# A change to a kernel

A Trainium2 kernel in Tile for eight cores. Each change is traced through the code before it is run; then its result is given, and at the end why.

## The inputs

From the reference program:

~~~python
D_MODEL = 2048
BATCH = 1
SEQ = 256
DEPTH = 2
N_DIFF_HEADS = 4
DIFF_HEAD_DIM = 128
DIFF_V_DIM = 2 * DIFF_HEAD_DIM
N_DIFF_MAPS = 2 * N_DIFF_HEADS
Q_BLOCK = 128
N_RET_HEADS = 4
RET_KEY_DIM = 256
RET_V_DIM = 256
RET_CHUNK = 128
ROPE_BASE = 10000.0
NUM_BUCKETS = 32
MAX_DISTANCE = 128
POOL_WINDOWS = (2, 4, 8, 16)
N_POOL_GROUPS = 4
POOL_GROUP_DIM = D_MODEL // N_POOL_GROUPS
D_FF = 5632
CONV_WIDTH = 3
EPS = 1e-6
NEG_INF = -1e30
DIFF_QK_WIDTH = N_DIFF_HEADS * 2 * DIFF_HEAD_DIM
DIFF_V_WIDTH = N_DIFF_HEADS * DIFF_V_DIM
RET_QK_WIDTH = N_RET_HEADS * RET_KEY_DIM
RET_V_WIDTH = N_RET_HEADS * RET_V_DIM
IN_SPLITS = (DIFF_QK_WIDTH, DIFF_QK_WIDTH, DIFF_V_WIDTH,
             RET_QK_WIDTH, RET_QK_WIDTH, RET_V_WIDTH, RET_V_WIDTH)
IN_WIDTH = sum(IN_SPLITS)
MIX_WIDTH = DIFF_V_WIDTH + RET_V_WIDTH
N_PAR_LAYERS = (DEPTH + 1) // 2
N_POOL_LAYERS = DEPTH // 2
kernel_name = "hybrid_diffattn_retention_pool_convffn"
_drawn_inputs = setup_float32
def setup_float32(seed: int = 0) -> dict:
    key = jax.random.key(0)
    ks = jax.random.split(key, 20)
    f32 = jnp.float32
    nrm = lambda k, shape, s: jax.random.normal(k, shape, f32) * s
    return {
        "x": nrm(ks[0], (BATCH, SEQ, D_MODEL), 1.0),
        "rel_bias": nrm(ks[1], (NUM_BUCKETS, N_DIFF_MAPS), 0.5),
        "mix_norm": 1.0 + nrm(ks[2], (DEPTH, D_MODEL), 0.02),
        "ffn_norm": 1.0 + nrm(ks[3], (DEPTH, D_MODEL), 0.02),
        "final_norm": 1.0 + nrm(ks[4], (D_MODEL,), 0.02),
        "w_in": nrm(ks[5], (N_PAR_LAYERS, D_MODEL, IN_WIDTH), D_MODEL ** -0.5),
        "w_out": nrm(ks[6], (N_PAR_LAYERS, MIX_WIDTH, D_MODEL), MIX_WIDTH ** -0.5),
        "lam_q1": nrm(ks[7], (N_PAR_LAYERS, DIFF_HEAD_DIM), 0.1),
        "lam_k1": nrm(ks[8], (N_PAR_LAYERS, DIFF_HEAD_DIM), 0.1),
        "lam_q2": nrm(ks[9], (N_PAR_LAYERS, DIFF_HEAD_DIM), 0.1),
        "lam_k2": nrm(ks[10], (N_PAR_LAYERS, DIFF_HEAD_DIM), 0.1),
        "diff_subln": 1.0 + nrm(ks[11], (N_PAR_LAYERS, DIFF_V_DIM), 0.02),
        "pool_w": nrm(ks[12], (N_POOL_LAYERS, N_POOL_GROUPS, POOL_GROUP_DIM, POOL_GROUP_DIM), POOL_GROUP_DIM ** -0.5),
        "pool_scale": 1.0 + nrm(ks[13], (N_POOL_LAYERS, D_MODEL), 0.02),
        "w_up": nrm(ks[14], (DEPTH, D_MODEL, 2 * D_FF), D_MODEL ** -0.5),
        "conv_w": nrm(ks[15], (DEPTH, CONV_WIDTH, 2 * D_FF), CONV_WIDTH ** -0.5),
        "conv_b": nrm(ks[16], (DEPTH, 2 * D_FF), 0.01),
        "w_down": nrm(ks[17], (DEPTH, D_FF, D_MODEL), D_FF ** -0.5),
    }
def setup_float32(seed=0):
    import zlib
    import numpy as np
    out = dict(_drawn_inputs(seed))
    spreads = {}
    factors = {'ffn_norm': 3.319,
     'final_norm': 2.865,
     'lam_k1': 3.146,
     'lam_q2': 3.07,
     'diff_subln': 5.341,
     'pool_scale': 4.934,
     'conv_b': 6.905}
    for name, (base, spread) in spreads.items():
        noise = np.random.default_rng([zlib.crc32(name.encode()), seed]).standard_normal(out[name].shape)
        drawn = base * np.exp(spread * noise) if base else spread * noise
        out[name] = __import__('jax').numpy.asarray(drawn.astype(out[name].dtype))
    for name, factor in factors.items():
        out[name] = (out[name] * factor).astype(out[name].dtype)
    return out
def setup_inputs():
    return {k: jnp.asarray(v).astype(jnp.bfloat16) for k, v in setup_float32(0).items()}
~~~

## The kernel

This version passes the check below.

~~~python
import math
import ml_dtypes
import numpy as np
import concourse.bass as bass
import concourse.tile as tile
from concourse import mybir
C8 = ("core_a", "core_b", "hbm")
GROUPS = [list(range(8))]
BF = mybir.dt.bfloat16
F32 = mybir.dt.float32
ALU = mybir.AluOpType
ACT = mybir.ActivationFunctionType
AX = mybir.AxisListType
ET = mybir.EngineType
D = 2048
KB = 16
FPC = 704
DFF = 5632
EPS = 1e-6
LAM_INIT = 0.8 - 0.6 * math.exp(-0.3 * 0)
WINDOWS = (2, 4, 8, 16)
def input_shard_spec():
    return {
        "rel_bias": (None, ("core_b", "hbm")),
        "w_out": (None, None, C8),
        "w_down": (None, None, C8),
        "pool_w": (None, ("core_a", "core_b"), None, "hbm"),
        "pool_scale": (None, C8),
        "ffn_norm": (None, C8),
        "final_norm": (C8,),
    }
def _bf(a):
    return np.ascontiguousarray(np.asarray(a, np.float32).astype(ml_dtypes.bfloat16))
def _bucket(dist):
    if dist < 16:
        return dist
    large = 16 + int(np.float32(np.log(np.float32(dist / 16.0))) / np.float32(math.log(8.0)) * np.float32(16))
    return min(large, 31)
def _consts():
    tok = np.arange(128)
    ident = np.eye(128)
    flip = np.eye(128)[::-1]
    cb = np.concatenate([ident, flip], axis=1)
    pb = np.zeros((128, 4, 3, 128))
    for g, w in enumerate(WINDOWS):
        for half in range(2):
            t = np.arange(128) + 128 * half
            cnt = np.minimum(t + 1.0, float(w))
            src = np.arange(128)[:, None] + 128 * half
            m = ((src <= t[None, :]) & (src > t[None, :] - w)) / cnt[None, :]
            m = m - (src == t[None, :])
            pb[:, g, half, :] = m
            if half == 1:
                srcp = np.arange(128)[:, None]
                pb[:, g, 2, :] = ((srcp > t[None, :] - w)) / cnt[None, :]
    oh = np.zeros((32, 384))
    mask = np.zeros((2, 384))
    for t in range(384):
        dist = 255 - t
        if dist >= 0:
            oh[_bucket(dist), t] = 1.0
        else:
            mask[:, t] = -1e30
    pos = np.arange(256, dtype=np.float32)
    inv = (1.0 / (np.float32(10000.0) ** np.linspace(0.0, 1.0, 128, dtype=np.float32))).astype(np.float32)
    ang = (inv[:, None] * pos[None, :]).astype(np.float32)
    rope = np.concatenate([np.cos(ang), np.sin(ang)], axis=1).astype(np.float32)
    dec = np.zeros((128, 8, 2, 128), np.float64)
    j = np.arange(128)[:, None]
    i = np.arange(128)[None, :]
    for c in range(8):
        lg = math.log(1.0 - 2.0 ** (-5.0 - (c % 4)))
        dec[:, c, 0, :] = np.where(i >= j, np.exp(np.maximum(i - j, 0) * lg), 0.0) / 16.0
        dec[:, c, 1, :] = np.exp((128 + i - j) * lg) / 16.0
    return dict(cb=_bf(cb), pb=_bf(pb.reshape(128, -1)), oh=_bf(oh), mask=mask.astype(np.float32),
                rope=rope, dec=dec.reshape(128, -1).astype(np.float32))
def kernel(tc: tile.TileContext, ins: dict, outs: list) -> None:
    nc = tc.nc
    pid = nc.partition_id()
    C = {k: nc.inline_tensor(v, name="cst_" + k) for k, v in _consts().items()}
    with (
        tc.sbuf_pool(name="wp", bufs=1) as wp,
        tc.sbuf_pool(name="cp", bufs=1) as cp,
        tc.sbuf_pool(name="ap", bufs=1) as ap,
        tc.psum_pool(name="ps", bufs=1) as ps,
        tc.tile_pool(name="dram", bufs=1, space=bass.MemoryType.DRAM) as dp,
    ):
        with tc.manual_schedule():
            _emit(tc, nc, pid, C, ins, outs, wp, cp, ap, ps, dp)
def _emit(tc, nc, pid, C, ins, outs, wp, cp, ap, ps, dp):
    V, A, G, PE, SP = nc.vector, nc.scalar, nc.gpsimd, nc.tensor, nc.sync
    early = tc.sbuf_pool(name="ep", bufs=1)
    ep = early.__enter__()
    turn = [0]
    def acc(name, shape=(128, 512), dt=F32):
        turn[0] += 1
        return ps.tile(list(shape), dt, name=name, tag=f"acc{turn[0] % 4}", bufs=1)
    def ups(name):
        return ps.tile([128, 2, 256], F32, name=name, tag="u", bufs=2)
    def tps(name, shape=(128, 512), dt=F32):
        return ps.tile(list(shape), dt, name=name, tag="t", bufs=2)
    xb = [[ap.tile([128, 8, 258], BF, name=f"x{t}_{i}") for i in range(2)] for t in range(2)]
    CUT = (0, 3, 5, 6)
    ra = [[ap.tile([128, 8, (CUT[i + 1] - CUT[i]) * 128], BF, name=f"ra{t}_{i}") for i in range(3)] for t in range(2)]
    wd0 = [wp.tile([128, n, 256], BF, name=f"wd0_{q}") for q, n in enumerate((20, 20, 8))]
    x0 = [wd0[0][:, 8 * t:8 * t + 8, :].rearrange("p a b -> p (a b)") for t in range(2)]
    junk = [wd0[1][:, 4 * i:4 * i + 4, :].rearrange("p a b -> p (a b)") for i in range(2)]
    shared = [b for p in xb + ra for b in p]
    ctx = tc.collective(replica_groups=GROUPS, shared_outs=[b[:] for b in shared], sems=23)
    cx = ctx.__enter__()
    sem = list(cx.sems)
    plan = [3, 5, 8, 10, 0, 0, 2, 1, 3, 0, 0, 5, 7, 11, 0]
    rest = []
    def exch(buf, src, by):
        s = sem.pop(0)
        inc = cx.remote_dma_broadcast_einops(buf, src, remote_sem=s, repeat="R p f -> S p R f")
        cx.wait_inc(s, inc, acquire=[buf])
        n = plan.pop(0) if plan else 0
        if n:
            hold.append(by)
        for f in rest[:n]:
            f()
        del rest[:n]
    wis = [wp.tile([128, 4 * 1408], BF, name=f"wi{q}", tag="wa", bufs=8) for q in range(4)]
    tails = [w[:, 5120:5632] for w in wis]
    wzt = cp.tile([128, 512], BF, name="wzt")
    wz = wzt[:]
    V.memset(wz, 0.0)
    scr = [wd0[2][0:8].rearrange("p a b -> p (a b)"), wd0[1][0:32, 8:12, :].rearrange("p a b -> p (a b)")]
    loads, hold = [], []
    mhalf = cp.tile([128, 1], F32, name="mhalf")
    V.memset(mhalf[:], -0.5)
    def wload(out, in_, ahead=800000):
        d = SP.dma_start(out=out, in_=in_)
        if hold:
            tc.add_manual_dep(d.ins, hold.pop().ins.name,
                              mybir.DependencyInfo(mybir.DependencyClass.Sync, mybir.DependencyReason.DATA),
                              reason="behind an exchange")
        size = 2
        for n in out.shape:
            size *= n
        held = 0
        for prev, n in reversed(loads):
            if held >= ahead:
                tc.add_manual_dep(d.ins, prev.ins.name,
                                  mybir.DependencyInfo(mybir.DependencyClass.Sync, mybir.DependencyReason.DATA),
                                  reason="limits the loads queued ahead of an exchange")
                break
            held += n
        loads.append((d, size))
        return d
    def load_x(t, a, b, eng=SP):
        for c in range(a, b):
            eng.dma_start(out=x0[t][:, c * 1024:(c + 1) * 1024],
                         in_=ins["x"][0, t * 128:(t + 1) * 128, c * 1024:(c + 1) * 1024])
    cb = cp.tile([128, 256], BF, name="cb")
    gn0 = ep.tile([18, 128], BF, name="gn0")
    load_x(0, 0, 2)
    A.dma_start(out=cb[:], in_=C["cb"][:, :])
    A.dma_start(out=gn0[0:16, :], in_=ins["mix_norm"][0, :].rearrange("(k d) -> k d", d=128))
    A.dma_start(out=gn0[16:18, :], in_=ins["diff_subln"][0, :].rearrange("(k d) -> k d", d=128))
    ident, flip = cb[:, 0:128], cb[:, 128:256]
    tl = cp.tile([128, 1], F32, name="tl")
    A.activation(tl[:], mhalf[:], ACT.Exp)
    oh = scr[1][0:32, 0:384]
    A.dma_start(out=oh, in_=C["oh"][:, :])
    rb = ep.tile([32, 2], BF, name="rb")
    A.dma_start(out=rb[:], in_=ins["rel_bias"][:, :])
    f2 = [ep.tile([128, 2, 256], F32, name=f"f2{t}") for t in range(2)]
    mk = f2[1][0:2].rearrange("p a b -> p (a b)")[:, 0:384]
    A.dma_start(out=mk, in_=C["mask"][:, :])
    cw = scr[0][0:8, 0:1408]
    lamv = tails[1][0:1, :].rearrange("p (a b) -> p a b", a=4)
    for n, nm in enumerate(("lam_q1", "lam_k1", "lam_q2", "lam_k2")):
        G.dma_start(out=lamv[:, n, :], in_=ins[nm][0:1, :])
    rope = ep.tile([128, 2, 256], F32, name="rope")
    xo2 = cp.tile([128, 2, 256], BF, name="xo2")
    xo = [xo2[:, t, :] for t in range(2)]
    gt = cp.tile([128, 5, 256], BF, name="gt")
    dec = ep.tile([128, 2, 128], F32, name="dec")
    def load_small():
        A.dma_start(out=dec[:], in_=C["dec"][:, bass.ds(pid * 256, 256)].rearrange("p (s t) -> p s t", s=2))
        for src, r0, r1 in ((ins["conv_w"][:, :, :].rearrange("l t f -> (l t) f"), 0, 6), (ins["conv_b"][:, :], 6, 8)):
            A.dma_start(out=cw[r0:r1, :].rearrange("r (s f) -> r s f", s=2), in_=src.rearrange("r (s f) -> r s f", s=2)[:, :, bass.ds(pid * FPC, FPC)])
    grow = wd0[1][0:1, 12:17, :]
    for n, src in enumerate((ins["ffn_norm"][0:1, :], ins["mix_norm"][1:2, bass.ds(pid * 256, 256)], ins["ffn_norm"][1:2, :],
                             ins["final_norm"][:].rearrange("(a d) -> a d", a=1), ins["pool_scale"][0:1, :])):
        G.dma_start(out=grow[:, n, :], in_=src)
    def gains(a, b):
        p = ps.tile([128, b - a, 256], F32, name=f"gain{a}", tag="u", bufs=2)
        PE.matmul(p[:], ones_bf[0:1, :], grow[:, a:b, :], start=True, stop=True)
        A.activation(gt[:, a:b, :], p[:], ACT.Copy)
    wi, wo = [], []
    for q in range(4):
        w = wis[q]
        v = w[:, 0:4096].rearrange("p (k s c) -> p k s c", k=4, s=4)
        for k in range(4):
            src = ins["w_in"][0, (4 * q + k) * 128:(4 * q + k + 1) * 128, :].rearrange("p (s c) -> p s c", c=1024)
            src = src[:, bass.ds((pid // 4) * 3, 4), bass.ds((pid % 4) * 256, 256)]
            SP.dma_start(out=v[:, k], in_=src)
            if (q, k) in ((0, 2), (1, 0)):
                load_x(1, q, q + 1)
        wi.append(v)
        wo.append(w[:, 4096:5120].rearrange("p (k c) -> p k c", k=4))
    SP.dma_start(out=rope[:], in_=C["rope"][:, :].rearrange("p (s t) -> p s t", s=2))
    ones = cp.tile([128, 128], F32, name="ones")
    V.memset(ones[:], 1.0)
    ones_bf = cp.tile([128, 128], BF, name="ones_bf")
    V.memset(ones_bf[:], 1.0)
    warm = ups("warm")
    for i in range(5):
        PE.matmul(warm[:].rearrange("p a b -> p (a b)"), wz[:, 0:128], wz, start=True, stop=True)
    def mul_g(eng, out, in_, g, n):
        if eng is V:
            V.tensor_tensor(out=out, in0=in_, in1=g.unsqueeze(2).to_broadcast([128, g.shape[1], n]), op=ALU.mult)
        else:
            for k in range(g.shape[1]):
                A.activation(out[:, k, :], in_[:, k, :], ACT.Copy, scale=g[:, k:k + 1])
    def rstd_col(name, parts, eps, p=128):
        r = cp.tile([128, 1], F32, name=name + "_r")
        s = parts[0]
        if len(parts) == 2:
            s = cp.tile([128, 1], F32, name=name + "_s")
            V.tensor_scalar(out=s[:], in0=parts[0], scalar1=parts[1], scalar2=eps, op0=ALU.add, op1=ALU.add)
            s = s[:]
        G.tensor_tensor(out=r[:], in0=s, in1=mhalf[:], op=ALU.pow)
        return r
    RB = {}
    def row_rstd(l, t, x):
        name = f"rs{l}{t}"
        s2 = cp.tile([128, 2], F32, name=name + "_ss")
        ja, jv = junk
        V.scalar_tensor_tensor(out=jv, in0=x[:, 1024:2048], scalar=1.0 / D, in1=x[:, 1024:2048], op0=ALU.mult, op1=ALU.mult, accum_out=s2[:, 1:2])
        A.activation(ja, x[:, 0:1024], ACT.Square, scale=D ** -0.5, accum_out=s2[:, 0:1])
        r = rstd_col(name, [s2[:, 0:1], s2[:, 1:2]], EPS)
        dg = ep.tile([128, 128], F32, name=name + "_dg", tag="dg", bufs=2)
        V.tensor_scalar(out=dg[:], in0=ident, scalar1=r[:], scalar2=None, op0=ALU.mult)
        return r, dg
    def row_bcast(l, t, dg):
        if l not in RB:
            RB[l] = ep.tile([128, 256], F32, name=f"RB{l}")
        p = tps(f"rbp{l}{t}", (128, 128))
        PE.matmul(p[:, :], ones[:], dg[:], start=True, stop=True)
        A.activation(RB[l][:, t * 128:(t + 1) * 128], p[:], ACT.Copy)
    hT = {}
    def transpose_in(l, t, x, g, q, eng, pool):
        if l not in hT:
            hT[l] = [ap.tile([128, 4, 256], BF, name=f"hT{l}_{i}", tag=f"hT{i}", bufs=2) for i in range(4)]
        tp = pool(f"tr{l}{t}{q}")
        for k in range(4):
            kb = 4 * q + k
            PE.transpose(tp[:, k, :], x[:, kb * 128:(kb + 1) * 128], ident)
        mul_g(eng, hT[l][q][:, :, t * 128:(t + 1) * 128], tp[:], g[:, 4 * q:4 * q + 4], 128)
    def tp_t(name):
        return tps(name, (128, 4, 128), BF)
    def tp_u(name):
        return ps.tile([128, 4, 128], BF, name=name, tag="u", bufs=2)
    def tp_a(name):
        return acc(name, (128, 4, 128), BF)
    gps = tps("gps", (128, 18), BF)
    PE.transpose(gps[:, :], gn0[:, :], ident[0:18, 0:18])
    gcol = cp.tile([128, 18], F32, name="gcol")
    V.tensor_copy(gcol[:], gps[:, :])
    g_mix0, g_sub = gcol[:, 0:16], gcol[:, 16:18]
    for q in range(4):
        transpose_in(-1, 0, x0[0], g_mix0, q, V if q < 3 else A, tp_t if q < 2 else tp_u)
    PA = [acc(f"PA{i}") for i in range(2)]
    PB = [acc(f"PB{i}") for i in range(2)]
    pqk, pgv = {}, {}
    for t, P in enumerate((PA, PB)):
        pqk[t] = P[0][:].rearrange("p (s m c) -> p s m c", s=2, m=2)
        pgv[t] = P[1][:]
    def proj(t, kb, parts=(0, 1)):
        w = wi[kb // 4][:, kb % 4]
        h = hT[-1][kb // 4][:, kb % 4, t * 128:(t + 1) * 128]
        st, sp = kb == 0, kb == 15
        if 0 in parts:
            for s in range(2):
                for m in range(2):
                    PE.matmul(pqk[t][:, s, m, :], w[:, s, m * 128:(m + 1) * 128], h, start=st and s == 0 and m == 0, stop=sp, skip_group_check=True)
        if 1 in parts:
            for m in range(2):
                PE.matmul(pgv[t][:, m * 128:(m + 1) * 128], w[:, 3, m * 128:(m + 1) * 128], h, start=st and m == 0, stop=sp, skip_group_check=True)
            PE.matmul(pgv[t][:, 256:512], h, w[:, 2, :], start=False, stop=sp, skip_group_check=True)
    nlam = cp.tile([128, 1], F32, name="nlam")
    def lambda_col():
        lj = cp.tile([1, 128], F32, name="lj")
        ls = cp.tile([1, 5], F32, name="ls")
        for n in range(2):
            V.scalar_tensor_tensor(out=lj[:], in0=lamv[:, 2 * n, :], scalar=1.0, in1=lamv[:, 2 * n + 1, :], op0=ALU.mult, op1=ALU.mult, accum_out=ls[:, n:n + 1])
        A.activation(ls[:, 2:4], ls[:, 0:2], ACT.Exp)
        V.tensor_scalar(out=ls[:, 4:5], in0=ls[:, 3:4], scalar1=ls[:, 2:3], scalar2=LAM_INIT, op0=ALU.subtract, op1=ALU.subtract)
        return ls[:, 4:5]
    def lambda_bcast(v):
        p = tps("lamp", (128, 1))
        PE.matmul(p[:, :], ones[0:1, :], v, start=True, stop=True)
        V.tensor_copy(nlam[:], p[:, :])
    bd = [None]
    def bias_row():
        bps = ps.tile([2, 384], F32, name="bps", tag="t", bufs=2)
        PE.matmul(bps[:, :], rb[:, :], oh, start=True, stop=True)
        bv = scr[1][0:2, 512:896]
        V.tensor_tensor(out=bv, in0=bps[:, :], in1=mk, op=ALU.add)
        bd[0] = dp.tile([2, 384], BF, name="bd")
        A.dma_start(out=bd[0][:], in_=bv)
    rx = [None, None]
    dgx = [None, None]
    for kb in range(16):
        proj(0, kb)
        if kb == 3:
            bias_row()
            nl = lambda_col()
        if kb == 2:
            rx[0], dgx[0] = row_rstd(-1, 0, x0[0])
        if kb == 5:
            row_bcast(-1, 0, dgx[0])
        if 6 <= kb <= 9:
            transpose_in(-1, 1, x0[1], g_mix0, kb - 6, V if kb % 2 == 0 else A, tp_t)
        if kb == 12:
            lambda_bcast(nl)
        if kb == 10:
            rx[1], dgx[1] = row_rstd(-1, 1, x0[1])
        if kb == 13:
            load_small()
            for c in range(2):
                G.tensor_copy(out=xo2[:, c, :], in_=x0[c][:, bass.ds(pid * 256, 256)])
        if kb == 3:
            gains(0, 2)
        if 9 <= kb <= 11:
            proj(1, kb - 9)
    TB = tails[2].rearrange("p (a b) -> p a b", a=2)
    bda = bd[0][:]
    SP.dma_start(out=TB, in_=bass.AP(bda.tensor, bda.offset, [[1, 128], [384, 2], [1, 256]]))
    wu, wd = [], []
    def up_tiles(l):
        tiles = [wp.tile([128, 4 * 1408], BF, name=f"wu{l}_{q}", tag="wa", bufs=8) for q in range(4)]
        tiles = [w[:].rearrange("p (k c) -> p k c", k=4) for w in tiles]
        wu.append(tiles)
    def load_up(l, a=0, b=20, ahead=800000):
        pieces = [(q, p) for p in ((768, 384, DFF), (0, 384, 0), (1152, 256, DFF + 384), (384, 320, 384), (704, 64, DFF + 640)) for q in range(4)]
        for q, (dst, n, off) in pieces[a:b]:
            src = ins["w_up"][l, q * 512:(q + 1) * 512, :].rearrange("(k p) c -> p k c", p=128)
            wload(wu[l][q][:, :, dst:dst + n], src[:, :, bass.ds(pid * FPC + off, n)], ahead)
    def down_tiles(l):
        if l == 0:
            wd.append([wd0[0][:], wd0[1][:], wd0[2][:, 0:4, :]])
        else:
            tiles = [wp.tile([128, 4 * 1408], BF, name=f"wd{l}_{q}", tag="wa", bufs=8) for q in range(3)]
            wd.append([w[:, 0:n * 256].rearrange("p (k c) -> p k c", k=n) for w, n in zip(tiles, (20, 20, 4))])
    def load_down(l, a=0, b=9):
        src = ins["w_down"][l, :, :]
        for r in range(a, b):
            if r < 8:
                wload(wd[l][r // 4][:, r % 4 * 5:r % 4 * 5 + 5, :], src[r * FPC:r * FPC + 640, :].rearrange("(k p) c -> p k c", p=128))
            else:
                for b in range(2):
                    wload(wd[l][2][b * 64:b * 64 + 64, :, :], src.rearrange("(a b q) c -> b q a c", b=2, q=FPC)[b, 640:704])
    up_tiles(0)
    for n in range(4):
        wload(wo[n], ins["w_out"][0, n * 512:(n + 1) * 512, :].rearrange("(k p) c -> p k c", p=128))
    load_up(0, 0, 3)
    down_tiles(0)
    pw = wp.tile([128, 4, 256], BF, name="pw")
    pb = cp.tile([128, 3, 128], BF, name="pb")
    wload(pb[:], C["pb"][:, bass.ds((pid // 2) * 384, 384)].rearrange("p (s t) -> p s t", s=3))
    def load_pool():
        wload(pw[:], ins["pool_w"][0, 0, :, :].rearrange("(k p) c -> p k c", p=128))
    load_pool()
    rest += [lambda k=k: load_up(0, k, k + 1) for k in range(3, 20)]
    rest += [lambda k=k: load_down(0, k, k + 1) for k in range(9)] + [lambda: (up_tiles(1), load_up(1, 0, 1))]
    rest += [lambda k=k: load_up(1, k, k + 1) for k in range(1, 20)] + [lambda k=k: load_down(1, k, k + 1) for k in range(9)]
    RBx = RB[-1]
    mT = [ep.tile([128, 2, 128], BF, name=f"mT{t}") for t in range(2)]
    kq = [[ep.tile([128, 2, 128], BF, name=f"{n}{t}") for t in range(2)] for n in "kq"]
    vv = [ep.tile([128, 256], BF, name=f"vv{t}") for t in range(2)]
    am = ep.tile([128, 256], BF, name="am")
    at = [ep.tile([128, 2, 128], BF, name=f"at{t}") for t in range(2)]
    sq = ep.tile([128, 2, 128], BF, name="sq")
    tm = ep.tile([128, 2, 128], F32, name="tm")
    dgo = ep.tile([128, 128], F32, name="dgo")
    cl = [cp.tile([128, 8], F32, name=f"cl{t}") for t in range(2)]
    def sl(t):
        return slice(t * 128, (t + 1) * 128)
    pos = [6]
    def pb_(n):
        for i in range(pos[0], pos[0] + n):
            proj(1, i // 2, (i % 2,))
        pos[0] += n
    def rb_(t):
        return RBx[:, sl(t)].unsqueeze(1).to_broadcast([128, 2, 128])
    fills = {}
    def fill(t):
        if fills.get(t):
            fills[t].pop(0)()
    def idle(n):
        w = ups(f"idle{turn[0]}")
        turn[0] += 1
        for i in range(n):
            PE.matmul(w[:].rearrange("p a b -> p (a b)"), wz[:, 0:128], wz, start=True, stop=True)
    def out_scaled(t, mp, factor, scale, silu=None):
        c = cl[t]
        A.activation(sq[:], mp[:], ACT.Square, scale=scale)
        if silu:
            silu()
        fill(t)
        m2 = tps(f"m2{t}", (128, 1))
        for m in range(2):
            PE.matmul(m2[:, :], sq[:, m, :], ones_bf[:, 0:1], start=m == 0, stop=m == 1)
        V.tensor_scalar(out=c[:, 6:7], in0=m2[:, :], scalar1=c[:, 2:3], scalar2=None, op0=ALU.add)
        G.tensor_tensor(out=c[:, 7:8], in0=c[:, 6:7], in1=mhalf[:], op=ALU.pow)
        V.tensor_tensor(out=tm[:], in0=mp[:], in1=factor, op=ALU.mult)
    robs = {}
    def rob_diag(t):
        V.tensor_scalar(out=dgo[:], in0=ident, scalar1=cl[t][:, 7:8], scalar2=None, op0=ALU.mult)
    def out_rstd(t):
        if t == 0:
            rob_diag(0)
        robs[t] = tps(f"rob{t}", (128, 128))
        PE.matmul(robs[t][:, :], ones[:], dgo[:], start=True, stop=True)
    def mixed_out(t):
        by = V.tensor_tensor(out=mT[t][:], in0=tm[:], in1=robs[t][:, :].unsqueeze(1).to_broadcast([128, 2, 128]), op=ALU.mult)
        exch(xb[t][1][:, :, 0:256], mT[t][:].rearrange("p a b -> p (a b)"), by)
    def d_heads(t):
        V.tensor_tensor(out=kq[0][t][:], in0=pqk[t][:, 1], in1=rb_(t), op=ALU.mult)
        V.scalar_tensor_tensor(out=kq[1][t][:], in0=pqk[t][:, 0], scalar=128.0 ** -0.5, in1=rb_(t), op0=ALU.mult, op1=ALU.mult)
        A.activation(vv[t][:], pgv[t][:, 256:512], ACT.Copy, scale=rx[t][:])
    def d_scores(t):
        n = 128 * (t + 1)
        sp_ = ups(f"sp{t}")
        for m in range(2):
            PE.matmul(sp_[:, m, 0:n], flip, TB[:, m, 256 - n:256], start=True, stop=False, skip_group_check=True)
            for j in range(t + 1):
                PE.matmul(sp_[:, m, sl(j)], kq[1][t][:, m, :], kq[0][j][:, m, :], start=False, stop=True, skip_group_check=True)
        V.tensor_reduce(out=cl[t][:, 0:2], in_=sp_[:, :, 0:n], axis=AX.X, op=ALU.max, negate=True)
        for m in (1, 0):
            A.activation(f2[t][:, m, 0:n], sp_[:, m, 0:n], ACT.Exp, bias=cl[t][:, m:m + 1], accum_out=cl[t][:, 4 + m:5 + m])
        if t == 1:
            A.activation(tl[:], mhalf[:], ACT.Silu)
        c = cl[t]
        V.reciprocal(c[:, 3:4], c[:, 5:6])
        V.scalar_tensor_tensor(out=c[:, 3:4], in0=c[:, 4:5], scalar=c[:, 3:4], in1=nlam[:], op0=ALU.mult, op1=ALU.mult)
        V.scalar_tensor_tensor(out=am[:, 0:n], in0=f2[t][:, 1, 0:n], scalar=c[:, 3:4], in1=f2[t][:, 0, 0:n], op0=ALU.mult, op1=ALU.add)
        V.tensor_scalar(out=c[:, 2:3], in0=c[:, 4:5], scalar1=c[:, 4:5], scalar2=EPS / (1.0 - LAM_INIT) ** 2, op0=ALU.mult, op1=ALU.mult)
        fill(t)
    def d_rest(t):
        atp = tps(f"atp{t}", (128, 2, 128), BF)
        for j in range(t + 1):
            PE.transpose(atp[:, j, :], am[:, sl(j)], ident)
        fill(t)
        V.tensor_copy(at[t][:, 0:t + 1, :], atp[:, 0:t + 1, :])
        mp = tps(f"dmp{t}", (128, 2, 128))
        for m in range(2):
            for j in range(t + 1):
                PE.matmul(mp[:, m, :], vv[j][:, m * 128:(m + 1) * 128], at[t][:, j, :], start=j == 0, stop=j == t)
        out_scaled(t, mp, g_sub.unsqueeze(2).to_broadcast([128, 2, 128]), 1.0 / (16.0 * (1.0 - LAM_INIT)))
        fill(t)
    def r_heads(t):
        cr = rope[:, :, sl(t)]
        mc, ms = f2[t][:, :, 0:128], f2[t][:, :, 128:256]
        for s, dst in ((1, kq[0][t]), (0, kq[1][t])):
            V.tensor_tensor(out=mc, in0=pqk[t][:, s], in1=cr[:, 0:1, :].to_broadcast([128, 2, 128]), op=ALU.mult)
            V.tensor_tensor(out=ms, in0=pqk[t][:, s], in1=cr[:, 1:2, :].to_broadcast([128, 2, 128]), op=ALU.mult)
            G.tensor_tensor(out=dst[:, 0, :], in0=mc[:, 0, :], in1=ms[:, 1, :], op=ALU.subtract)
            V.tensor_tensor(out=dst[:, 1, :], in0=mc[:, 1, :], in1=ms[:, 0, :], op=ALU.add)
        c = cl[t]
        V.tensor_scalar(out=c[:, 0:1], in0=rx[t][:], scalar1=rx[t][:], scalar2=None, op0=ALU.mult)
        V.reciprocal(c[:, 1:2], c[:, 0:1])
        V.tensor_scalar(out=c[:, 2:3], in0=c[:, 1:2], scalar1=EPS, scalar2=None, op0=ALU.mult)
        A.activation(vv[t][:], pgv[t][:, 256:512], ACT.Copy, scale=c[:, 0:1])
    def r_gate(t):
        mc, ms = f2[t][:, :, 0:128], f2[t][:, :, 128:256]
        V.tensor_tensor(out=mc, in0=pgv[t][:, 0:256].rearrange("p (m c) -> p m c", m=2), in1=rb_(t), op=ALU.mult)
        return lambda: A.activation(ms, mc, ACT.Silu)
    def r_scores(t):
        sp_ = ups(f"rsp{t}")
        for s in range(t + 1):
            for m in range(2):
                PE.matmul(sp_[:, s, 0:128], kq[0][t - s][:, m, :], kq[1][t][:, m, :], start=m == 0, stop=m == 1)
        fill(t)
        V.tensor_tensor(out=at[t][:, 0:t + 1, :], in0=sp_[:, 0:t + 1, 0:128], in1=dec[:, 0:t + 1, :], op=ALU.mult)
    def r_rest(t, silu):
        fill(t)
        mp = tps(f"rmp{t}", (128, 2, 128))
        for m in range(2):
            for s in range(t + 1):
                PE.matmul(mp[:, m, :], vv[t - s][:, m * 128:(m + 1) * 128], at[t][:, s, :], start=s == 0, stop=s == t)
        out_scaled(t, mp, f2[t][:, :, 128:256], 1.0 / 16.0, silu)
        fill(t)
    def publish(name, t, base, g, buf, square=None):
        xn = cp.tile([128, 256], F32, name=f"xo_{name}{t}", tag=f"xn{t}", bufs=2)
        V.tensor_tensor(out=xn[:], in0=base, in1=xo[t], op=ALU.add)
        s = cp.tile([128, 258], BF, name=f"sx_{name}{t}", tag="sx", bufs=2)
        j = cp.tile([128, 256], BF, name=f"sj_{name}{t}", tag="sj", bufs=1)
        ms = s[:, 256:258].bitcast(F32)
        if square is V:
            V.scalar_tensor_tensor(out=j[:], in0=xn[:], scalar=1.0 / D, in1=xn[:], op0=ALU.mult, op1=ALU.mult, accum_out=ms)
        else:
            A.activation(j[:], xn[:], ACT.Square, scale=D ** -0.5, accum_out=ms)
        by = V.tensor_tensor(out=s[:, 0:256], in0=xn[:], in1=gt[:, g, :], op=ALU.mult)
        xo[t] = xn[:]
        exch(buf[:].bitcast(F32), s[:].bitcast(F32), by)
    def rows_rstd(name, buf):
        s = cp.tile([128, 1], F32, name=name + "_t")
        j = cp.tile([128, 8, 1], F32, name=name + "_j")
        V.scalar_tensor_tensor(out=j[:], in0=buf[:, :, 256:258].bitcast(F32), scalar=EPS / 8, in1=ones[:, 0:8].unsqueeze(2), op0=ALU.add, op1=ALU.mult, accum_out=s[:])
        return rstd_col(name, [s[:]], EPS)
    def bank(name, n, shape=(128, 512), dt=F32):
        return ps.tile(list(shape), dt, name=name, tag=f"acc{n}", bufs=1)
    def out_mm(t, p=None):
        p = p or bank(f"o{t}", (1, 0)[t], (128, 256))
        for k in range(16):
            PE.matmul(p[:, :], xb[t][1][:, k // 2, (k % 2) * 128:(k % 2 + 1) * 128], wo[k // 4][:, k % 4, :], start=k == 0, stop=k == 15)
        return p
    def arms(d, r):
        with tc.If(pid < 4) as cmp:
            d()
        with cmp.Else():
            r()
    nrm = cp.tile([128, 11], F32, name="nrm")
    dgt = [cp.tile([128, 128], BF, name=f"dgb{t}") for t in range(2)]
    hts = [[ap.tile([128, 4, 256], BF, name=f"hT{l}_{i}", tag=f"hT{i}", bufs=2) for i in range(4)] for l in range(2)]
    hT[0], hT[1] = hts
    def norm(l, t, buf):
        V.scalar_tensor_tensor(out=nrm[:, 3:11].unsqueeze(2), in0=buf[:, :, 256:258].bitcast(F32), scalar=EPS / 8, in1=ones[:, 0:8].unsqueeze(2), op0=ALU.add, op1=ALU.mult, accum_out=nrm[:, 0:1])
        G.tensor_tensor(out=nrm[:, 1:2], in0=nrm[:, 0:1], in1=mhalf[:], op=ALU.pow)
    def norm_diag(l, t):
        V.tensor_scalar(out=dgt[t][:], in0=ident, scalar1=nrm[:, 1:2], scalar2=None, op0=ALU.mult)
    def norm_T(l, t, buf):
        for q in range(4):
            name = f"tr{l}{t}{q}"
            n = ((2, 3, None, 0) if (l, t) == (0, 0) else (None, None, 1, 2) if (l, t) == (1, 1) else (None, None, (3, 0)[t], 2))[q]
            tp = tps(name, (128, 4, 128)) if n is None else bank(name, n, (128, 4, 128))
            for k in range(4):
                kb = 4 * q + k
                PE.matmul(tp[:, k, :], buf[:, kb // 2, (kb % 2) * 128:(kb % 2 + 1) * 128], dgt[t][:], start=True, stop=True)
            dst = hT[l][q][:, :, t * 128:(t + 1) * 128]
            if q % 2 == 0:
                A.activation(dst, tp[:], ACT.Copy)
            else:
                V.tensor_copy(dst, tp[:])
    cc = cp.tile([128, 11, 8], F32, name="cc")
    def conv_cols():
        cps = tps("cps", (128, 11, 8), BF)
        for b in range(11):
            if b == 5:
                PE.transpose(cps[0:64, b, :], cw[:, 640:704], ident[0:8, 0:8])
                PE.transpose(cps[64:128, b, :], cw[:, 1344:1408], ident[0:8, 0:8])
            else:
                c = b * 128 if b < 5 else 704 + (b - 6) * 128
                PE.transpose(cps[:, b, :], cw[:, c:c + 128], ident[0:8, 0:8])
        A.activation(cc[:], cps[:], ACT.Copy)
    def d_first():
        pos[0] = 6
        fills[0] = [lambda n=n: pb_(n) for n in (8, 2, 2, 5)]
        d_heads(0)
        pb_(3)
        d_scores(0)
        d_rest(0)
    def r_first():
        pos[0] = 6
        fills[0] = [lambda n=n: pb_(n) for n in (1, 1, 2, 5)]
        A.activation(tl[:], mhalf[:], ACT.Silu)
        r_heads(0)
        pb_(11)
        r_scores(0)
        r_rest(0, r_gate(0))
        A.activation(tl[:], mhalf[:], ACT.Exp)
    actb = [ap.tile([128, 6, 128], BF, name=f"act{i}") for i in range(2)]
    arms(d_first, r_first)
    out_rstd(0)
    mixed_out(0)
    row_bcast(-1, 1, dgx[1])
    for part in (0, 1):
        for kb in range(13, 16):
            proj(1, kb, (part,))
    o0 = bank("o0", 1, (128, 256))
    def d_heads_out():
        d_heads(1)
        d_scores(1)
        out_mm(0, o0)
    def r_heads_out():
        r_heads(1)
        A.activation(tl[:], mhalf[:], ACT.Silu)
        out_mm(0, o0)
    arms(d_heads_out, r_heads_out)
    publish("a", 0, o0[:, :], 0, xb[0][0], V)
    def d_second():
        fills[1] = [lambda: (conv_cols(), idle(2)), lambda: idle(2), lambda: idle(3)]
        d_rest(1)
    def r_second():
        fills[1] = [lambda: conv_cols(), lambda: idle(2), lambda: idle(2), lambda: idle(3)]
        r_scores(1)
        r_rest(1, r_gate(1))
    arms(d_second, r_second)
    norm(0, 0, xb[0][0])
    def up_mm(l, t, j, g):
        lo, n = (0, 128) if t == 0 else (126, 130)
        b = j + 6 * g
        name = f"u{l}{t}{j}{g}"
        if g or j == 5:
            u = bank(name, (3, 3, 0, 1)[2 * l + t] if j == 5 else 1 + j % 2, (128, 256))
        else:
            u = ps.tile([128, 256], F32, name=name, tag="u", bufs=2)
        for kb in range(16):
            PE.matmul(u[:, 0:n], wu[l][kb // 4][:, kb % 4, b * 128:(b + 1) * 128],
                      hT[l][kb // 4][:, kb % 4, lo:lo + n], start=kb == 0, stop=kb == 15)
        return u
    gains(2, 4)
    gains(4, 5)
    for k in range(4):
        G.tensor_tensor(out=pw[:, k, :], in0=pw[:, k, :], in1=gt[:, 4, :], op=ALU.mult)
    rob_diag(1)
    norm_diag(0, 0)
    norm_T(0, 0, xb[0][0])
    out_rstd(1)
    mixed_out(1)
    def conv(l, t, j, g, u):
        h = 0 if t == 0 else 2
        b = j + 6 * g
        y = ap.tile([128, 128], F32, name=f"y{l}{t}{j}{g}", tag=f"y{g}", bufs=3)
        A.activation(y[:], u[:, h:h + 128], ACT.Identity, bias=cc[:, b, 6 + l:7 + l], scale=cc[:, b, l * 3 + 2:l * 3 + 3])
        def tap(d):
            a = d if t == 0 else 0
            V.scalar_tensor_tensor(out=y[:, a:128], in0=u[:, h + a - d:h + 128 - d], scalar=cc[:, b, l * 3 + 2 - d:l * 3 + 3 - d],
                                   in1=y[:, a:128], op0=ALU.mult, op1=ALU.add)
        return y, tap
    def up_pair(l, t, j, mid=(), pe=()):
        if j < 5:
            u = up_mm(l, t, j, 1)
            for f in mid:
                f()
            yg, gtap = conv(l, t, j, 1, u)
            gtap(1)
        u = up_mm(l, t, j, 0)
        for f in pe:
            f()
        y, tap = conv(l, t, j, 0, u)
        tap(1)
        if j < 5:
            gtap(2)
            A.activation(yg[:], yg[:], ACT.Silu)
        tap(2)
        act = actb[t]
        if j < 5:
            by = (G if j in (0, 1, 3) else V).tensor_tensor(out=act[:, j, :], in0=yg[:], in1=y[:], op=ALU.mult)
        else:
            sgt = ap.tile([128, 128], F32, name=f"sg{l}{t}{j}", tag="y1", bufs=3)
            A.activation(sgt[0:64, :], y[64:128, :], ACT.Silu)
            if late5:
                late5.pop()()
            for h in range(2):
                by = V.tensor_tensor(out=act[h * 64:h * 64 + 64, 5, :], in0=sgt[0:64, :], in1=y[0:64, :], op=ALU.mult)
        for i in range(3):
            if j + 1 == CUT[i + 1]:
                exch(ra[t][i][:], act[:, CUT[i]:CUT[i + 1], :].rearrange("p a b -> p (a b)"), by)
    late5 = []
    def up_half(l, t, pe, post, done=0, mid={}):
        for j in range(done, 6):
            up_pair(l, t, j, mid.get(j, ()), pe.get(j, ()))
            for f in post.get(j, ()):
                f()
    held1 = {}
    def out_1():
        held1["p"] = out_mm(1)
    up_half(0, 0, {1: [out_1], 3: [lambda: norm_diag(0, 1)]},
            {1: [lambda: publish("a", 1, held1["p"][:, :], 0, xb[1][0])], 2: [lambda: norm(0, 1, xb[1][0])]},
            0, {4: [lambda: norm_T(0, 1, xb[1][0])]})
    early.__exit__(None, None, None)
    late = tc.sbuf_pool(name="lp", bufs=1, reuse_waits="tile")
    lp = late.__enter__()
    dn = {}
    def down(l, t, i, a=0, b=8):
        if i == 0 and a == 0:
            dn[l, t] = bank(f"dn{l}{t}", (3, 0)[t], (128, 256))
        for r in range(a, b):
            for j in range(CUT[i], CUT[i + 1]):
                k = j - CUT[i]
                if j < 5:
                    PE.matmul(dn[l, t][:, :], ra[t][i][:, r, k * 128:(k + 1) * 128], wd[l][r // 4][:, r % 4 * 5 + j, :], start=i == 0 and r == 0 and k == 0, stop=False)
                elif r % 2:
                    PE.matmul(dn[l, t][:, :], ra[t][i][:, r - 1, :], wd[l][2][:, r // 2, :], start=False, stop=r == 7)
    def pair_up(t):
        p = ra[t][2][64:128].rearrange("p (a b) c -> p a b c", b=2)
        V.tensor_copy(p[:, :, 0, :], p[:, :, 1, :])
    hp, pT = {}, {}
    def pool_norm(t):
        r = rows_rstd(f"ph{t}", xb[t][1])
        hp[t] = lp.tile([128, 2, 256], BF, name=f"hp{t}"), r
    def pool_h(t):
        h, r = hp[t]
        hp[t] = h
        V.tensor_scalar(out=h[:], in0=xb[t][1][:, bass.ds((pid // 2) * 2, 2), 0:256], scalar1=r[:], scalar2=None, op0=ALU.mult)
    def pool_mix(t):
        pp = tps(f"pp{t}", (128, 4, 128))
        for k in range(4):
            for j in range(t + 1):
                PE.matmul(pp[:, k, :], hp[j][:, k // 2, (k % 2) * 128:(k % 2 + 1) * 128], pb[:, 2 if j < t else t, :], start=j == 0, stop=j == t)
        pT[t] = lp.tile([128, 4, 128], BF, name=f"pT{t}", tag="pT", bufs=1)
        A.activation(pT[t][:, 0:2, :], pp[:, 0:2, :], ACT.Copy)
        V.tensor_copy(pT[t][:, 2:4, :], pp[:, 2:4, :])
    yps = {}
    def pool_proj(t):
        yps[t] = tps(f"yp{t}", (128, 256))
        for k in range(4):
            PE.matmul(yps[t][:, :], pT[t][:, k, :], pw[:, k, :], start=k == 0, stop=k == 3)
    def pool_out(t):
        publish("p", t, yps[t][:, :], 2, xb[t][0])
    def final(t):
        r = rows_rstd(f"fr{t}", xb[t][1])
        o = lp.tile([128, D], BF, name=f"fo{t}", tag="fo", bufs=1)
        for c in range(2):
            h = slice(c * 1024, (c + 1) * 1024)
            V.tensor_scalar(out=o[:, h].rearrange("p (r c) -> p r c", r=4), in0=xb[t][1][:, c * 4:c * 4 + 4, 0:256], scalar1=r[:], scalar2=None, op0=ALU.mult)
            (A if t and c else SP).dma_start(out=outs[0][0, t * 128:(t + 1) * 128, h], in_=o[:, h])
    def pool_half(l, t, pt, done=0, pe={}, post={}, mid={}):
        a = done + 1
        up_half(l, t, {a: [lambda: pool_h(pt)], a + 1: [lambda: pool_proj(pt), lambda: pool_out(pt)], **pe}, post, done,
                {a: [lambda: pool_norm(pt)], a + 1: [lambda: pool_mix(pt)], **mid})
    for j in range(2):
        up_pair(0, 1, j)
    down(0, 0, 0, 0, 6)
    up_pair(0, 1, 2)
    pair_up(0)
    down(0, 0, 0, 6, 8)
    down(0, 0, 1)
    down(0, 0, 2)
    publish("d", 0, dn[0, 0][:, :], 1, xb[0][1])
    late5.append(lambda: (down(0, 1, 0, 0, 3), pool_proj(0), pool_out(0)))
    up_half(0, 1, {4: [lambda: pool_h(0)], 5: [lambda: pool_mix(0)]}, {}, 3, {4: [lambda: pool_norm(0)]})
    down(0, 1, 0, 3, 8)
    norm(1, 0, xb[0][0])
    down(0, 1, 1)
    norm_diag(1, 0)
    norm_T(1, 0, xb[0][0])
    pair_up(1)
    down(0, 1, 2)
    down_tiles(1)
    publish("d", 1, dn[0, 1][:, :], 1, xb[1][1])
    pool_half(1, 0, 1, 0, {4: [lambda: norm_diag(1, 1)], 5: [lambda: norm_T(1, 1, xb[1][0])]}, {}, {4: [lambda: norm(1, 1, xb[1][0])]})
    for j in range(5):
        up_pair(1, 1, j)
    pair_up(0)
    for i in range(3):
        down(1, 0, i)
    publish("d2", 0, dn[1, 0][:, :], 3, xb[0][1])
    up_pair(1, 1, 5)
    final(0)
    last = [bank(f"dn11_{h}", (0, 2)[h], (128, 128)) for h in range(2)]
    def down_part(i, h):
        c = slice(h * 128, (h + 1) * 128)
        for r in range(8):
            for j in range(CUT[i], CUT[i + 1]):
                k = j - CUT[i]
                if j < 5:
                    PE.matmul(last[h][:, :], ra[1][i][:, r, k * 128:(k + 1) * 128], wd[1][r // 4][:, r % 4 * 5 + j, c], start=i == 0 and r == 0 and k == 0, stop=False)
                elif r % 2:
                    PE.matmul(last[h][:, :], ra[1][i][:, r - 1, :], wd[1][2][:, r // 2, c], start=False, stop=r == 7)
    lms = lp.tile([128, 12], F32, name="lms")
    eighth = lp.tile([128, 8], F32, name="eighth")
    V.memset(eighth[:], 0.125)
    def send_part(h):
        c = slice(h * 128, (h + 1) * 128)
        xn = lp.tile([128, 128], F32, name=f"lx{h}")
        V.tensor_tensor(out=xn[:], in0=last[h][:, :], in1=xo[1][:, c], op=ALU.add)
        sx = lp.tile([128, 130], BF, name=f"ls{h}")
        j = lp.tile([128, 128], BF, name=f"lj{h}")
        A.activation(j[:], xn[:], ACT.Square, scale=D ** -0.5, accum_out=sx[:, 128:130].bitcast(F32))
        by = V.tensor_tensor(out=sx[:, 0:128], in0=xn[:], in1=gt[:, 3, c], op=ALU.mult)
        exch(xb[1][h][:, :, 0:130].bitcast(F32), sx[:].bitcast(F32), by)
    def final_parts():
        parts = [xb[1][h][:, :, 128:130].bitcast(F32) for h in range(2)]
        o8, o1 = lms[:, 0:8].unsqueeze(2), ones[:, 0:8].unsqueeze(2)
        V.scalar_tensor_tensor(out=o8, in0=parts[0], scalar=EPS / 8, in1=eighth[:].unsqueeze(2), op0=ALU.add, op1=ALU.mult, accum_out=lms[:, 8:9])
        V.scalar_tensor_tensor(out=o8, in0=parts[1], scalar=lms[:, 8:9], in1=o1, op0=ALU.add, op1=ALU.mult, accum_out=lms[:, 9:10])
        G.tensor_tensor(out=lms[:, 10:11], in0=lms[:, 9:10], in1=mhalf[:], op=ALU.pow)
        o = lp.tile([128, D], BF, name="fo_last")
        for n, (a, b) in enumerate(((0, 2), (2, 5), (5, 8))):
            for h in range(2):
                V.tensor_scalar(out=o[:, a * 256:b * 256].rearrange("p (r s c) -> p r s c", r=b - a, s=2)[:, :, h, :],
                                in0=xb[1][h][:, a:b, 0:128], scalar1=lms[:, 10:11], scalar2=None, op0=ALU.mult)
            (SP, A, SP)[n].dma_start(out=outs[0][0, 128:256, a * 256:b * 256], in_=o[:, a * 256:b * 256])
    pair_up(1)
    for i, h in ((0, 0), (0, 1), (1, 0), (2, 0)):
        down_part(i, h)
    send_part(0)
    for i in (1, 2):
        down_part(i, 1)
    send_part(1)
    final_parts()
    ctx.__exit__(None, None, None)
    late.__exit__(None, None, None)
~~~

## The check

Each version is built for the chip and then run in the instruction-level simulator with its race detector on. The run must end, and the outputs must be finite and agree with the reference within bounds. A version can fail by a data race, a semaphore race, a deadlock, NaN or inf, wrong values, a read of memory that it has not written, or a refusal by the build. The simulator fills memory that was never written with NaN and refuses most reads of bytes that still belong to an earlier tile. Tile gives a tile its slot at its first write; tiles of one tag take their slots in the order in which the code first writes them, while other ready work may be reordered; a deadlock over slots is found when the kernel is built. The race detector takes semaphore waits and drains, with what follows from them, as order. Queue order serves between TensorE's matmuls and transposes, except in the row-tile case below; on another engine it does not order a compute instruction's write after an earlier compute instruction's read, whatever the distance. It also counts as data races, when nothing orders them, two engines on one PSUM bank and 32-partition quadrant, reads included; two matmuls from different row tiles of one tiling mode into one bank and quadrant; and two Pool instructions in which different Q7 cores both read or both write the same 16 partitions, the cores being counted from each operand's start partition. A wait on an engine's compute instruction covers its earlier compute instructions. Most reads of SBUF or PSUM bytes last written under another tensor's name are refused, padding included.

## Change 1, to the kernel above

~~~diff
--- before.py
+++ after.py
@@ -528,7 +528,7 @@
     def norm_T(l, t, buf):
         for q in range(4):
             name = f"tr{l}{t}{q}"
-            n = ((2, 3, None, 0) if (l, t) == (0, 0) else (None, None, 1, 2) if (l, t) == (1, 1) else (None, None, (3, 0)[t], 2))[q]
+            n = ((2, 3, None, 0) if (l, t) == (0, 0) else (None, None, 3, 2) if (l, t) == (1, 1) else (None, None, (3, 0)[t], 2))[q]
             tp = tps(name, (128, 4, 128)) if n is None else bank(name, n, (128, 4, 128))
             for k in range(4):
                 kb = 4 * q + k
@@ -598,7 +598,7 @@
         b = j + 6 * g
         name = f"u{l}{t}{j}{g}"
         if g or j == 5:
-            u = bank(name, (3, 3, 0, 1)[2 * l + t] if j == 5 else 1 + j % 2, (128, 256))
+            u = bank(name, (3, 3, 0, 1)[2 * l + t] if j == 5 else 0 if (l, t, j) == (0, 1, 0) else 1 + j % 2, (128, 256))
         else:
             u = ps.tile([128, 256], F32, name=name, tag="u", bufs=2)
         for kb in range(16):
@@ -681,7 +681,7 @@
                     PE.matmul(dn[l, t][:, :], ra[t][i][:, r - 1, :], wd[l][2][:, r // 2, :], start=False, stop=r == 7)
     def pair_up(t):
         p = ra[t][2][64:128].rearrange("p (a b) c -> p a b c", b=2)
-        V.tensor_copy(p[:, :, 0, :], p[:, :, 1, :])
+        (G if t else V).tensor_copy(out=p[:, :, 0, :], in_=p[:, :, 1, :])
     hp, pT = {}, {}
     def pool_norm(t):
         r = rows_rstd(f"ph{t}", xb[t][1])
~~~

### Trace

1. The diff, hunk by hunk.
   - Hunk 1: in `norm_T`, the (1, 1) case, q=2 moves from tag acc1 to tag acc3. The shape stays (128, 4, 128) F32, one 2 KiB bank.
   - Hunk 2: in `up_mm`, the g=1 tile of (l, t, j) = (0, 1, 0) moves from acc1 to acc0. The shape is (128, 256) F32, with 130 columns written.
   - Hunk 3: `pair_up(1)` moves from VectorE to GpSimd, on `ra[1][2]`, partitions 64 to 127. `pair_up(0)` stays on VectorE.

2. Hunk 2, earlier holders of acc0. `acc` counts turns 1 to 4, so PA is acc1 and acc2, and PB is acc3 and acc0. PB[1], which is `pgv[1]`, is last read in `d_heads(1)` or `r_gate(1)`. `norm_T(0, 0)` q=3 then takes acc0. `out_mm(1)` takes `(1, 0)[1]` = acc0 at j=1 and is read by `publish("a", 1, ...)`. `norm_T(0, 1)`, at mid of j=4, takes `(3, 0)[1]` = acc0 for q=2, and `A.activation(dst, tp[:], ACT.Copy)` reads it at once. Every one of these readers is written before `up_pair(0, 1, 0)`.

3. Hunk 2, later holders. Does anything claim acc0 while the new tile still has readers? Its readers are `conv`, `gtap(1)` and `gtap(2)`, all inside `up_pair(0, 1, 0)`. The next acc0 tile is dn01, first written in `late5` at j=5. j=1 uses acc2, j=2 uses acc1, j=3 acc2, j=4 acc1. The slot cycle is open: the PE waits for ScalarE's q=2 copy, which itself needs only PE work already issued.

4. Hunk 2, bytes. With t=1, n=130, `u[:, 0:n]` is written with start at kb=0. Reads run over columns 2..129, then 1..128 and 0..127. All are written under this name.

5. Hunk 1, acc3. Holders in order from u0050 on: u0050 (j=5, index 0), dn00, u0150 (j=5, index 1), then `norm_T(1, 0)` q=2. dn00 is read by `publish("d", 0, ...)` before u0150 is written; u0150 is read by `conv` before `norm_T(1, 0)`. That last tile is read by a ScalarE copy.
   `norm_T(1, 1)` runs as `pe` of j=5 in `pool_half(1, 0, 1, ...)`, after u1050 has gone into acc0, `(3, 3, 0, 1)[2]`. Is dn10 live on acc3 by then? No: `down(1, 0, 0)` comes after `up_pair(1, 1, 4)`, and dn10 then waits only for the q=2 copy.
   q=3 keeps acc2, whose previous tile u1031 is finished. The `start=True` of each of the four k matmuls clears bits only in its own tile's bank, and each k block is a single matmul, so nothing accumulates across the clears.

6. Hunk 3, legality. `G.tensor_copy(out=..., in_=...)` already appears for `xo2`. Both operands are SBUF bf16, start partition 64, pattern [64, 4, 128]; no PSUM is touched. Source rows are odd and destination rows even, so they do not overlap.

7. Hunk 3, order. The bytes arrive through `exch(ra[t][i][:], ...)`, whose `cx.wait_inc(s, inc, acquire=[buf])` precedes the copy. Readers are the matmuls on `ra[t][i][:, r - 1, :]`; Tile tracks that cross-engine read-after-write and puts a semaphore on it.
   Could the layer 1 exchange overwrite odd rows still being read? The copy is a tracked access of `ra[1][2]`, and the matmuls that wait for it follow it; their sums go out in `publish("d", 1, ...)`, and every core needs that exchange before it sends the layer 1 bytes of `ra[1][2]`. The collective's internals are not printed, but changing the engine leaves the access set alone.
   Could two Q7 cores meet? The only Pool compute on `ra[1][2]` is this copy, twice, always starting at partition 64, so between its two runs the core mapping is identical; against Pool instructions that start at partition 0 it differs.

8. Hunk 3, queue. In layer 0, does Pool block something its own wait needs? The awaited act exchange is issued before the copy on every core, and `norm(1, 0)`'s pow is also earlier. Of the later Pool work, `pool_norm(1)` needs xb data that follow `down(0, 1, 2)` anyway. In layer 1, `final(0)`'s pow precedes the copy, and its d2 exchange was issued by every core earlier. No circular wait appears.

9. Weighing. No fault was found. The riskiest access is the Pool copy on the shared buffer; against the exchanges it is closed by the acquire before it, the tracked dependency of the `down` matmuls after it and the exchange of their sums. Both bank moves land where the former tile's last reader precedes in code. The forecast is a pass.

Verdict before the run: it passes the check (chance of passing: 88 in 100).

### Result

The version passed the check.

## Why change 1 passed

A near version deadlocked:

~~~text
concourse.bass_interp.DeadlockException: Deadlock detected!
Tile tr013_1192 (needed by I-1193, InstMatmult from kernel.py::535) is waiting for a slot of tag 'acc2' of pool 'ps' (bufs=1); all of that tag's slots are held by u0041_1157.
If the tiles on a line above must be live at the same time, raise bufs= for their tag or give some of them another tag.
Core 0, ins I-1194, InstMatmult from kernel.py::535 deadlocked waiting for instruction I-1193, InstMatmult from kernel.py::535 to start in instruction I-1194
Core 0, ins I-1195, InstMatmult from kernel.py::535 deadlocked waiting for instruction I-1194, InstMatmult from kernel.py::535 to start in instruction I-1195
[cut]
~~~

From that version to this one:

~~~diff
--- before.py
+++ after.py
@@ -529,5 +529,5 @@
         for q in range(4):
             name = f"tr{l}{t}{q}"
-            n = ((2, 3, None, 0) if (l, t) == (0, 0) else (None, None, 1, 2) if (l, t) == (1, 1) else (None, None, (3, 0)[t], 2))[q]
+            n = ((2, 3, None, 0) if (l, t) == (0, 0) else (None, None, 3, 2) if (l, t) == (1, 1) else (None, None, (3, 0)[t], 2))[q]
             tp = tps(name, (128, 4, 128)) if n is None else bank(name, n, (128, 4, 128))
             for k in range(4):
@@ -598,6 +598,6 @@
         b = j + 6 * g
         name = f"u{l}{t}{j}{g}"
-        if j == 5 or g != (j == 0):
-            u = bank(name, (3, 3, 0, 1)[2 * l + t] if j == 5 else 2 - j % 2, (128, 256))
+        if g or j == 5:
+            u = bank(name, (3, 3, 0, 1)[2 * l + t] if j == 5 else 0 if (l, t, j) == (0, 1, 0) else 1 + j % 2, (128, 256))
         else:
             u = ps.tile([128, 256], F32, name=name, tag="u", bufs=2)
~~~

The easiest break is a PSUM tag reused while its last tile still awaits readers behind the new writer. `norm_T(0, 1, xb[1][0])` runs in `mid` of `up_pair(0, 0, 4)`: after `up_mm` has filled u0041, before `conv` reads it. It takes acc0 for q=2 and acc2 for q=3.

Here `1 + j % 2` puts u0041 in acc1, and acc2 holds u0031, whose readers are all issued earlier.

The near version's `2 - j % 2` gave j=4 acc2. Its message says so: tr013 waits for acc2, held by u0041. That slot frees only after `conv` and both gate taps. VectorE must first do the q=3 `V.tensor_copy(dst, tp[:])`, which needs tr013, and `gtap(2)` stands behind `tap(1)`, which needs TensorE matmuls queued behind tr013's. The cycle closes.

The rule comes from the message and the check: with `bufs=1`, a tile waits until its tag's holder is released.

The new placements keep to it. u0101 in acc0 follows the q=2 copy and precedes dn01; tr112 in acc3 follows tr102 and precedes dn10.

On a chip. No chip run of this version is shown, and a pass in the simulator leaves that open.

The trace in hindsight. The forecast was right. Steps 2, 3 and 5 decided it: each new acc0 or acc3 tile was placed between a holder whose readers are issued earlier and a next holder that comes later. 

Step 2 looked at `norm_T(0, 1)` only for its acc0 tile; the acc2 tile of q=3, on which the near version stopped, was left unexamined beside u0041. Step 7 left the collective's internals unseen and rested on the tracked accesses and the exchange behind them. The pass settles, for the simulator, the open doubts about the Pool copy of `pair_up(1)` and about slot cycles on acc0 and acc3.

To carry over. When tiles move between single-buffer PSUM tags, list for every matmul group inserted between a tile's write and its readers which tag it takes, and check that the tile still to be read holds a different one.
